# A change to a kernel

A Trainium2 kernel in Tile for eight cores. Each change is traced through the code before it is run; then its result is given, and at the end why.

## The inputs

From the reference program:

~~~python
D_MODEL = 1024
BATCH = 1
SEQ = 2048
DEPTH = 1
CHUNK = 64
LRU_WIDTH = 512
LRU_HEADS = 8
LRU_HEAD_DIM = LRU_WIDTH // LRU_HEADS
LRU_CONV_WIDTH = 4
LRU_C = 8.0
GMLP_WIDTH = 512
GMLP_GROUPS = 4
GMLP_GROUP_DIM = GMLP_WIDTH // GMLP_GROUPS
GMLP_BLOCK = 128
MIX_WIDTH = LRU_WIDTH + GMLP_WIDTH
IN_COLS = 2 * LRU_WIDTH + 2 * GMLP_WIDTH
D_FF = 3 * D_MODEL
FFN_CONV_WIDTH = 3
N_MOD = 6
EPS = 1e-6
kernel_name = "hybrid_rglru_gmlp_convffn_block"
_first_inputs = setup_float32
_narrow_inputs = setup_float32
~~~

The reference program's inputs, by name, type and shape, before any split over the cores:

~~~text
x: bfloat16 [1, 2048, 1024]
c: bfloat16 [1, 1024]
w_ada: bfloat16 [1, 1024, 6144]
b_ada: bfloat16 [1, 6144]
g_mix_pre: bfloat16 [1, 1024]
g_mix_post: bfloat16 [1, 1024]
w_in: bfloat16 [1, 1024, 2048]
conv_w: bfloat16 [1, 4, 512]
conv_b: bfloat16 [1, 512]
w_rgate: bfloat16 [1, 8, 64, 64]
b_rgate: bfloat16 [1, 8, 64]
w_igate: bfloat16 [1, 8, 64, 64]
b_igate: bfloat16 [1, 8, 64]
lru_a: bfloat16 [1, 512]
v_norm_g: bfloat16 [1, 512]
v_norm_b: bfloat16 [1, 512]
w_spatial: bfloat16 [1, 4, 128, 128]
b_spatial: bfloat16 [1, 4, 128]
g_lru_out: bfloat16 [1, 512]
g_gmlp_out: bfloat16 [1, 512]
w_out: bfloat16 [1, 1024, 1024]
g_ffn_pre: bfloat16 [1, 1024]
g_ffn_post: bfloat16 [1, 1024]
w_up: bfloat16 [1, 1024, 6144]
ffn_conv_w: bfloat16 [1, 3, 6144]
ffn_conv_b: bfloat16 [1, 6144]
w_down: bfloat16 [1, 3072, 1024]
~~~

## The kernel

This version passes the check below.

~~~python
import contextlib
from concourse import bass, mybir
from concourse.libnrt import (
    TRN2_NUM_CORES_PER_NODE,
    PhysicalAddress,
    get_dma_mask_from_physical,
    logical_to_physical_core_id,
)
from concourse.masks import make_identity
AF = mybir.ActivationFunctionType
OP = mybir.AluOpType
F32 = mybir.dt.float32
BF = mybir.dt.bfloat16
AX = mybir.AxisListType
ET = mybir.EngineType
EPS = 1e-6
ALL8 = ("core_a", "core_b", "hbm")
EARLY = 8
def input_shard_spec():
    return {"c": (None, ALL8), "w_ada": (None, ALL8, None)}
def kernel(tc, ins, outs):
    nc = tc.nc
    ins = {k: v[:] for k, v in ins.items()}
    out = outs[0][:][0]
    x = ins["x"][0]
    groups = [list(range(8))]
    w_in, w_out, w_up, w_down = (ins[k][0] for k in ("w_in", "w_out", "w_up", "w_down"))
    w_ada = ins["w_ada"][0]
    sync_dep = mybir.DependencyInfo(mybir.DependencyClass.Sync, mybir.DependencyReason.DATA)
    with (
        tc.sbuf_pool(name="const", bufs=1) as cp,
        tc.sbuf_pool(name="ring", bufs=8) as wp,
        tc.sbuf_pool(name="work", bufs=2) as tp,
        tc.psum_pool(name="ps", bufs=8) as pp,
        contextlib.ExitStack() as stack,
        tc.manual_schedule(engines={ET.PE, ET.Activation, ET.DVE, ET.Pool, ET.SP}),
    ):
        mp = stack.enter_context(tc.sbuf_pool(name="mid", bufs=1))
        def ps(shape=(128, 512), dt=F32):
            return pp.tile(list(shape), dt, tag="ps", name="ps")
        def rows(ap):
            return ap.flatten().rearrange("(r p) -> r p", p=128)
        V, A, P, T = nc.vector, nc.scalar, nc.gpsimd, nc.tensor
        flight = []
        def stream(dst, src, after=None):
            d = nc.sync.dma_start(out=dst, in_=src)
            if len(flight) >= 3:
                tc.add_manual_dep(d.ins, flight[-3], sync_dep, reason="bounded queue")
            if after is not None:
                tc.add_manual_dep(d.ins, after, sync_dep, reason="after a send")
            flight.append(d.ins.name)
        def kmaj(w, c0, after=None, nm="wk"):
            t = wp.tile([128, 8, 512], BF, tag="w", name=nm)
            src = w[:, c0 : c0 + 512].rearrange("(k p) c -> p k c", p=128)
            stream(t[:, 0:4, :], src[:, 0:4, :])
            stream(t[:, 4:8, :], src[:, 4:8, :], after)
            return t
        def rmaj(w, r0, after=None, nm="wr"):
            t = wp.tile([128, 4, 1024], BF, tag="w", name=nm)
            src = w[r0 : r0 + 512, :].rearrange("(k p) c -> p k c", p=128)
            stream(t[:, 0:2, :], src[:, 0:2, :])
            stream(t[:, 2:4, :], src[:, 2:4, :], after)
            return t
        ones = cp.tile([128, 512], BF, name="ones")
        V.memset(ones[:], 1.0)
        xb = cp.tile([128, 2, 1024], BF, name="xb")
        xh = mp.tile([4, 1024], BF, name="xh")
        spid = nc.sync.partition_id()
        for dst, row, n in ((xb[:, 1, :], spid * 256 + 128, 128), (xh[:], (spid * 256 + 2044) % 2048, 4),
                            (xb[:, 0, :], spid * 256, 128)):
            nc.sync.dma_start(out=dst, in_=x[bass.ds(row, n), :])
        c_t = cp.tile([128, 1], BF, name="c_t")
        A.dma_start(out=c_t[:], in_=ins["c"].rearrange("a p -> p a"))
        ada01 = mp.tile([128, 2048], BF, tag="m4a", name="ada01")
        A.dma_start(out=ada01[:, 0:1024], in_=w_ada[:, 0:1024])
        A.dma_start(out=ada01[:, 1024:2048], in_=w_ada[:, 1024:2048])
        la = cp.tile([128, 4], BF, name="la")
        A.dma_start(out=la[:], in_=ins["lru_a"][0].rearrange("(b p) -> p b", p=128))
        dum = cp.tile([128, 1], F32, name="dum")
        A.activation(dum[:], ones[:, 0:1], AF.Tanh)
        def rowset(names, eng, nm):
            n = sum(k for _, k in names)
            t = mp.tile([n, 128], BF, name=nm)
            off, pos = {}, 0
            for name, k in names:
                eng.dma_start(out=t[pos : pos + k, :], in_=rows(ins[name]))
                off[name] = pos
                pos += k
            return t, off
        pE, offE = rowset(
            [("b_ada", 48), ("g_mix_pre", 8), ("conv_w", 16), ("conv_b", 4), ("b_rgate", 4), ("b_igate", 4)], P, "pE"
        )
        parts, everys = [], []
        for i, n in enumerate((16, 8, 24)):
            parts.append(cp.tile([128, n], F32, name=f"part{i}"))
            everys.append(cp.tile([128, 8, n], F32, name=f"every{i}"))
        class Gather:
            def __init__(self, dst, name):
                self.dst = dst
                self.ctx = tc.collective(replica_groups=groups, shared_outs=[dst], sems=1, stream=name)
                self.cc = self.ctx.__enter__()
            def send(self, src):
                cc = self.cc
                (recv,) = cc.sems
                inc = cc.remote_dma_broadcast_einops(self.dst, src, remote_sem=recv, repeat="R p f -> S p R f")
                cc.wait_inc(recv, inc, acquire=[self.dst])
                self.ctx.__exit__(None, None, None)
        x_mod0 = Gather(everys[0][:], "mod0")
        ident = cp.tile([128, 128], BF, name="ident")
        make_identity(nc, ident[:])
        mhalf = cp.tile([128, 2], F32, name="mhalf")
        V.memset(mhalf[:], -0.5)
        mrow = cp.tile([128, 8], F32, name="mrow")
        V.memset(mrow[:], 1.0)
        V.memset(mrow[:, 0:1], 0.0)
        cA = cp.tile([128, 4, 9], F32, name="cA")
        cH = cp.tile([128, 4, 9], F32, name="cH")
        V.memset(cA[:], 0.0)
        V.memset(cH[:], 0.0)
        hall = cp.tile([128, 9, 16], BF, name="hall")
        V.memset(hall[:, 0, :], 0.0)
        wg = []
        for nm in ("w_rgate", "w_igate"):
            t = cp.tile([128, 4, 128], BF, name="bd_" + nm)
            V.memset(t[:], 0.0)
            wg.append(t)
        zeros = mp.tile([128, 256], F32, name="zeros")
        V.memset(zeros[:], 0.0)
        vpid = V.partition_id()
        mask = cp.tile([128, 1], F32, name="mask")
        V.tensor_copy(out=mask[:], in_=mrow[:, bass.ds(vpid, 1)])
        def tiny(nm, n=1, p=128, bufs=2):
            return tp.tile([p, n], F32, tag=nm, name=nm, bufs=bufs)
        def pw(dst, src):
            n = src.shape[-1]
            P.tensor_tensor(out=dst, in0=src, in1=mhalf[: src.shape[0], 0:n], op=OP.pow)
        def keep_busy(n):
            pw_ = ps()
            for _ in range(n):
                T.matmul(pw_[:], lhsT=ones[:, 0:128], rhs=ones[:], start=True, stop=True)
        keep_busy(5)
        cth = cp.tile([128, 1], F32, name="cth")
        A.activation(cth[:], c_t[:], AF.Tanh, scale=0.5)
        chalf = cp.tile([128, 1], F32, name="chalf")
        V.tensor_scalar(out=chalf[:], in0=c_t[:], scalar1=0.5, scalar2=None, op0=OP.mult)
        cact = cp.tile([128, 1], BF, name="cact")
        V.scalar_tensor_tensor(out=cact[:], in0=cth[:], scalar=1.0, in1=chalf[:], op0=OP.add, op1=OP.mult)
        def mod_mm(pm, src, b0, b1):
            for b in range(b0, b1):
                T.matmul(pm[:, b : b + 1], lhsT=src[:, b * 128 : (b + 1) * 128], rhs=cact[:], start=True, stop=True)
        pm0 = ps((128, 16))
        mod_mm(pm0, ada01, 0, 8)
        keep_busy(3)
        mod_mm(pm0, ada01, 8, 16)
        ab = cp.tile([128, 4], F32, name="ab")
        e = cp.tile([128, 4], F32, name="e")
        d = cp.tile([128, 4], F32, name="d")
        s = cp.tile([128, 4], F32, name="s")
        s2 = cp.tile([128, 4], F32, name="s2")
        acc = cp.tile([128, 4], F32, name="acc")
        relu = cp.tile([128, 4], F32, name="relu")
        sp = cp.tile([128, 4], F32, name="sp")
        sp2 = cp.tile([128, 4], F32, name="sp2")
        spm4 = cp.tile([128, 4], F32, name="spm4")
        def softplus():
            yield V.tensor_scalar(out=d[:], in0=e[:], scalar1=2.0, scalar2=None, op0=OP.add)
            yield V.reciprocal(out=d[:], in_=d[:])
            yield V.tensor_tensor(out=s[:], in0=e[:], in1=d[:], op=OP.mult)
            yield V.tensor_tensor(out=s2[:], in0=s[:], in1=s[:], op=OP.mult)
            yield V.tensor_scalar(out=acc[:], in0=s2[:], scalar1=1.0 / 15, scalar2=None, op0=OP.mult)
            for kk in (13, 11, 9, 7, 5, 3):
                yield V.scalar_tensor_tensor(
                    out=acc[:], in0=acc[:], scalar=1.0 / kk, in1=s2[:], op0=OP.add, op1=OP.mult
                )
            yield V.tensor_scalar(
                out=relu[:], in0=la[:], scalar1=-1.0, scalar2=0.0, op0=OP.mult, op1=OP.max
            )
            yield V.scalar_tensor_tensor(out=acc[:], in0=acc[:], scalar=1.0, in1=s[:], op0=OP.add, op1=OP.mult)
            yield V.scalar_tensor_tensor(
                out=sp[:], in0=acc[:], scalar=2.0, in1=relu[:], op0=OP.mult, op1=OP.add
            )
            yield V.tensor_scalar(out=sp2[:], in0=sp[:], scalar1=2.0, scalar2=None, op0=OP.mult)
            yield V.tensor_scalar(out=spm4[:], in0=sp[:], scalar1=-4.0, scalar2=None, op0=OP.mult)
        soft = softplus()
        def step(n):
            for _ in range(n):
                next(soft, None)
        xn = mp.tile([128, 2, 1024], BF, tag="m4b", name="xn")
        scr = tp.tile([128, 1024], BF, tag="scq", name="scq")
        xhs = mp.tile([4, 1024], BF, name="xhs")
        sah, sch, rh = tiny("sah"), tiny("sch"), tiny("rh")
        sums = {t: (tiny("sa"), tiny("sb"), tiny("sc"), tiny("r")) for t in (1, 0)}
        rx = {}
        def stat_a(t):
            sa, sb, sc, r = sums[t]
            A.activation(scr[:, 0:512], xb[:, t, 0:512], AF.Square, accum_out=sa[:])
            V.scalar_tensor_tensor(
                out=scr[:, 512:1024], in0=xb[:, t, 512:1024], scalar=1.0, in1=xb[:, t, 512:1024],
                op0=OP.mult, op1=OP.mult, accum_out=sb[:],
            )
        def stat_b(t):
            sa, sb, sc, r = sums[t]
            V.tensor_scalar(out=sc[:], in0=sb[:], scalar1=sa[:], scalar2=1024 * EPS, op0=OP.add, op1=OP.add)
            pw(r[:], sc[:])
            rx[t] = r
        def xnorm(t):
            V.tensor_scalar(
                out=xn[:, t, :], in0=xb[:, t, :], scalar1=rx[t][:], scalar2=32.0, op0=OP.mult, op1=OP.mult
            )
        stat_a(1)
        A.activation(xhs[:], xh[:], AF.Square, accum_out=sah[0:4])
        stat_b(1)
        p0_copy = V.tensor_copy(out=parts[0][:], in_=pm0[:, 0:16]).ins.name
        x_mod0.send(parts[0][:])
        x_mod1 = Gather(everys[1][:], "mod1")
        stat_a(0)
        A.activation(ab[:], la[:], AF.Abs)
        A.activation(e[:], ab[:], AF.Exp, scale=-1.0)
        V.tensor_scalar(out=sch[0:4], in0=sah[0:4], scalar1=1024 * EPS, scalar2=None, op0=OP.add)
        pw(rh[0:4], sch[0:4])
        xnorm(1)
        stat_b(0)
        step(1)
        V.tensor_scalar(out=xhs[:], in0=xh[:], scalar1=rh[0:4], scalar2=32.0, op0=OP.mult, op1=OP.mult)
        step(1)
        xnorm(0)
        cE = cp.tile([128, 84], F32, name="cE")
        ptE = ps((128, 84), BF)
        banks = [ps((128, 3, 260), BF) for _ in range(3)]
        def bank(k, lo, hi):
            return banks[k // 3][:, k % 3, lo:hi]
        def transp(t):
            for k in range(8):
                T.transpose(bank(k, 4 + t * 128, 132 + t * 128), xn[:, t, k * 128 : (k + 1) * 128], ident[:])
        transp(1)
        T.transpose(ptE[:], pE[:], ident[0:84, 0:84])
        A.copy(cE[:], ptE[:])
        for k in range(8):
            T.transpose(bank(k, 0, 4), xhs[:, k * 128 : (k + 1) * 128], ident[0:4, 0:4])
        sh1 = cp.tile([128, 16], F32, name="sh1")
        V.tensor_reduce(out=sh1[:], in_=everys[0][:].rearrange("p r f -> p f r"), axis=AX.X, op=OP.add)
        def colE(name, i=0, n=1):
            return cE[:, offE[name] + i : offE[name] + i + n]
        transp(0)
        keep_busy(1)
        dconv = mp.tile([128, 4, 4, 128], BF, name="dconv")
        def diag(b, eng):
            for k in range(4):
                w = colE("conv_w", 4 * k + b)
                if eng is V:
                    step(1)
                    V.tensor_scalar(out=dconv[:, b, k, :], in0=ident[:], scalar1=w, scalar2=None, op0=OP.mult)
                else:
                    A.activation(dconv[:, b, k, :], ident[:], AF.Copy, scale=w)
        S1 = cp.tile([128, 8], F32, name="S1")
        V.tensor_tensor(out=sh1[:], in0=sh1[:], in1=colE("b_ada", 0, 16), op=OP.add)
        V.scalar_tensor_tensor(
            out=S1[:], in0=sh1[:, 8:16], scalar=1.0, in1=colE("g_mix_pre", 0, 8), op0=OP.add, op1=OP.mult
        )
        hT = mp.tile([128, 8, 288], BF, name="hT")
        def modulate(eng, dst, src, k, S, sh):
            if eng is V:
                V.tensor_scalar(
                    out=dst, in0=src, scalar1=S[:, k : k + 1], scalar2=sh[:, k : k + 1], op0=OP.mult, op1=OP.add
                )
            else:
                A.activation(dst, src, AF.Identity, scale=S[:, k : k + 1], bias=sh[:, k : k + 1])
        KORD = (0, 3, 1, 2, 4, 5, 6, 7)
        for k in KORD:
            modulate(A if k // 3 == 1 else V, hT[:, k, 28:288], bank(k, 0, 260), k, S1, sh1)
            step(1)
        diag(0, V)
        diag(1, A)
        diag(2, A)
        win = {}
        t = wp.tile([128, 8, 512], BF, tag="w", name="win0")
        src0 = w_in[:, 0:512].rearrange("(k p) c -> p k c", p=128)
        stream(t[:, 0:4, :], src0[:, 0:4, :])
        stream(t[:, 4:6, :], src0[:, 4:6, :], p0_copy)
        stream(t[:, 6:8, :], src0[:, 6:8, :])
        win[0] = t
        for i, nm in enumerate(("w_rgate", "w_igate")):
            wv = ins[nm][0].rearrange("(b two) i j -> two i b j", two=2)
            for h in range(2):
                nc.sync.dma_start(out=wg[i][h * 64 : h * 64 + 64, :, h * 64 : h * 64 + 64], in_=wv[h])
        ada2 = mp.tile([128, 1024], BF, name="ada2")
        stream(ada2[:], w_ada[:, 2048:3072])
        win[3] = kmaj(w_in, 1536, None, "win3")
        win[2] = kmaj(w_in, 1024, None, "win2")
        win[1] = kmaj(w_in, 512, None, "win1")
        wout = {}
        wout[0] = rmaj(w_out, 0, None, "wout0")
        wsp = mp.tile([128, 4, 128], BF, name="wsp")
        P.dma_start(out=wsp[:], in_=ins["w_spatial"][0].rearrange("g i j -> i g j"))
        vnb = mp.tile([128, 512], BF, name="vnb")
        P.dma_start(out=vnb[:], in_=ins["v_norm_b"].broadcast_to([128, 512]))
        bsp = mp.tile([1, 512], BF, name="bsp")
        P.dma_start(out=bsp[:], in_=ins["b_spatial"].rearrange("a g i -> a (g i)"))
        pL, offL = rowset(
            [("g_mix_post", 8), ("g_ffn_pre", 8), ("g_ffn_post", 8), ("g_lru_out", 4), ("g_gmlp_out", 4),
             ("v_norm_g", 4)], P, "pL",
        )
        pb = mp.tile([96, 128], BF, name="pb")
        pc = mp.tile([96, 128], BF, name="pc")
        fcw = rows(ins["ffn_conv_w"])
        P.dma_start(out=pb[:], in_=fcw[0:96, :])
        P.dma_start(out=pc[0:48, :], in_=fcw[96:144, :])
        P.dma_start(out=pc[48:96, :], in_=rows(ins["ffn_conv_b"]))
        av = mp.tile([128, 4, 256], F32, name="av")
        qv = mp.tile([128, 4, 256], F32, name="qv")
        hl = mp.tile([128, 4, 256], F32, name="hl")
        Ac = mp.tile([128, 4, 256], F32, name="Ac")
        carry = cp.tile([128, 2, 4], F32, name="carry")
        pz, zbs, pxs, xcbs, pgs, tis = {}, {}, {}, {}, {}, {}
        def z_mm(b, lo=0, hi=8):
            if lo == 0:
                pz[b] = ps((128, 259))
            for k in KORD[lo:hi]:
                T.matmul(
                    pz[b][:], lhsT=win[0][:, k, b * 128 : (b + 1) * 128], rhs=hT[:, k, 29:288],
                    start=(k == 0), stop=(k == 7),
                )
        def z_out(b):
            zbs[b] = tp.tile([128, 259], BF, tag="zb", name="zb", bufs=3)
            V.tensor_copy(out=zbs[b][:, 3:259], in_=pz[b][:, 3:259])
            V.tensor_scalar(out=zbs[b][:, 0:3], in0=pz[b][:, 0:3], scalar1=mask[:], scalar2=None, op0=OP.mult)
        def conv_mm(b):
            pxs[b] = ps((128, 256))
            for k in range(4):
                T.matmul(
                    pxs[b][:], lhsT=dconv[:, b, k, :], rhs=zbs[b][:, k : k + 256], start=(k == 0), stop=(k == 3)
                )
        def conv_out(b):
            xcbs[b] = tp.tile([128, 256], BF, tag="xcb", name="xcb", bufs=4)
            V.tensor_scalar(out=xcbs[b][:], in0=pxs[b][:], scalar1=colE("conv_b", b), scalar2=None, op0=OP.add)
        def gates_mm(b):
            pgs[b] = ps((128, 2, 256))
            for i in range(2):
                row = offE[("b_rgate", "b_igate")[i]] + b
                T.matmul(
                    pgs[b][:, i, :], lhsT=pE[:], rhs=ident[0:84, row : row + 1].broadcast_to([84, 256]),
                    start=True, stop=False,
                )
                T.matmul(pgs[b][:, i, :], lhsT=wg[i][:, b, :], rhs=xcbs[b][:], start=False, stop=True)
        def gate_act(b):
            tri = tp.tile([128, 2, 256], F32, tag="tri", name="tri")
            A.activation(tri[:], pgs[b][:], AF.Tanh, scale=0.5)
            A.activation(av[:, b, :], tri[:, 0, :], AF.Exp, scale=spm4[:, b : b + 1], bias=spm4[:, b : b + 1])
            A.activation(qv[:, b, :], tri[:, 0, :], AF.Tanh, scale=sp2[:, b : b + 1], bias=sp2[:, b : b + 1])
            tis[b] = tri
        def gate_in(b):
            ti = tis[b][:, 1, :]
            if b < 3:
                P.tensor_tensor(out=ti, in0=ti, in1=xcbs[b][:], op=OP.mult)
                P.tensor_tensor(out=hl[:, b, :], in0=ti, in1=xcbs[b][:], op=OP.add)
            else:
                V.scalar_tensor_tensor(out=hl[:, b, :], in0=ti, scalar=1.0, in1=xcbs[b][:], op0=OP.add, op1=OP.mult)
        def gate_vec(b):
            V.scalar_tensor_tensor(
                out=hl[:, b, :], in0=av[:, b, :], scalar=1.0, in1=hl[:, b, :], op0=OP.add, op1=OP.mult
            )
        def decay_scan(b):
            V.tensor_tensor_scan(
                out=Ac[:, b, :], data0=av[:, b, :], data1=zeros[:], initial=1.0, op0=OP.mult, op1=OP.add
            )
        uT = mp.tile([128, 2, 4, 128], BF, name="uT")
        gT = mp.tile([128, 2, 4, 128], BF, name="gT")
        vn = mp.tile([128, 2, 512], BF, name="vn")
        pv, pu, pg = {}, {}, {}
        def v_mm(t, k0=0, k1=8):
            if k0 == 0:
                pv[t] = ps()
            for k in range(k0, k1):
                T.matmul(
                    pv[t][:], lhsT=hT[:, k, 32 + t * 128 : 160 + t * 128], rhs=win[3][:, k, :],
                    start=(k == 0), stop=(k == 7),
                )
        def c_mm(dst, t, w):
            dst[t] = ps((128, 4, 128))
            for b in range(4):
                for k in range(8):
                    T.matmul(
                        dst[t][:, b, :], lhsT=w[:, k, b * 128 : (b + 1) * 128],
                        rhs=hT[:, k, 32 + t * 128 : 160 + t * 128], start=(k == 0), stop=(k == 7),
                    )
        def colL(name, i=0, n=1):
            return cL[:, offL[name] + i : offL[name] + i + n]
        wsT = mp.tile([128, 4, 128], BF, name="wsT")
        Tb = mp.tile([128, 4, 128], F32, name="Tb")
        cL = cp.tile([128, 36], F32, name="cL")
        fcol = cp.tile([128, 192], F32, name="fcol")
        call = cp.tile([128, 8, 8], F32, name="call")
        gcs = {}
        def mod_cols(i, b0, n, name):
            m = cp.tile([128, n], F32, name=name)
            V.tensor_reduce(out=m[:], in_=everys[i][:].rearrange("p r f -> p f r"), axis=AX.X, op=OP.add)
            V.tensor_tensor(out=m[:], in0=m[:], in1=colE("b_ada", b0, n), op=OP.add)
            return m
        def gate_cols(nm, m):
            gcs[nm] = cp.tile([128, 8], BF, name="gc" + nm)
            V.scalar_tensor_tensor(
                out=gcs[nm][:], in0=m, scalar=32.0, in1=colL(nm, 0, 8), op0=OP.mult, op1=OP.mult
            )
        def gate_rows(nm, G):
            for half in range(2):
                pG = ps()
                for k in range(4):
                    kk = half * 4 + k
                    T.matmul(
                        pG[:, k * 128 : (k + 1) * 128], lhsT=gcs[nm][:, kk : kk + 1].broadcast_to([128, 128]),
                        rhs=ident[:], start=True, stop=True,
                    )
                A.copy(G[:, half * 512 : (half + 1) * 512], pG[:])
        z_mm(0, 0, 4)
        z_mm(1, 0, 4)
        z_mm(0, 4, 8)
        z_mm(1, 4, 8)
        z_out(0)
        step(20)
        z_mm(2, 0, 4)
        conv_mm(0)
        z_out(1)
        conv_out(0)
        z_mm(2, 4, 8)
        gates_mm(0)
        conv_mm(1)
        gate_act(0)
        diag(3, V)
        conv_out(1)
        z_mm(3, 0, 4)
        gates_mm(1)
        z_out(2)
        gate_act(1)
        conv_mm(2)
        z_mm(3, 4, 8)
        conv_out(2)
        z_out(3)
        gates_mm(2)
        gate_act(2)
        conv_mm(3)
        gate_in(0)
        decay_scan(0)
        conv_out(3)
        gate_in(1)
        pm1 = ps((128, 8))
        gates_mm(3)
        gate_act(3)
        gate_in(2)
        mod_mm(pm1, ada2, 0, 8)
        ptL = ps((128, 36), BF)
        T.transpose(ptL[:], pL[:], ident[0:36, 0:36])
        pt = ps((128, 192), BF)
        T.transpose(pt[:, 0:96], pb[:], ident[0:96, 0:96])
        T.transpose(pt[:, 96:192], pc[:], ident[0:96, 0:96])
        ptW = ps((128, 4, 128), BF)
        for g in range(4):
            T.transpose(ptW[:, g, :], wsp[:, g, :], ident[:])
        gate_vec(0)
        decay_scan(1)
        V.tensor_copy(out=parts[1][:], in_=pm1[:, 0:8])
        x_mod1.send(parts[1][:])
        x_carry = Gather(call[:], "carry")
        v_mm(1)
        gate_vec(1)
        decay_scan(2)
        gate_vec(2)
        gate_in(3)
        decay_scan(3)
        gate_vec(3)
        V.tensor_copy(out=carry[:, 0, :], in_=Ac[:, :, 255])
        V.tensor_copy(out=wsT[:], in_=ptW[:])
        P.memset(wsT[64:128, :, 0:64], 0.0)
        V.tensor_copy(out=cL[:], in_=ptL[:])
        for b in range(0, 4, 2):
            A.activation(qv[:, b : b + 2, :], qv[:, b : b + 2, :], AF.Sqrt, scale=0.25)
        A.copy(fcol[:], pt[:])
        c_mm(pu, 1, win[2])
        def bx(b):
            (P if b > 1 else V).tensor_tensor(out=hl[:, b, :], in0=hl[:, b, :], in1=qv[:, b, :], op=OP.mult)
        def state_scan(b):
            V.tensor_tensor_scan(
                out=hl[:, b, :], data0=av[:, b, :], data1=hl[:, b, :], initial=0.0, op0=OP.mult, op1=OP.add
            )
        md1 = mod_cols(1, 16, 8, "md1")
        gate_cols("g_mix_post", md1[:])
        bx(2)
        bx(3)
        bx(0)
        bx(1)
        for b in range(4):
            state_scan(b)
        h_copy = V.tensor_copy(out=carry[:, 1, :], in_=hl[:, :, 255]).ins.name
        c_mm(pg, 1, win[1])
        pT = ps((128, 4, 128))
        for g in range(4):
            T.matmul(pT[:, g, :], lhsT=vnb[:, g * 128 : (g + 1) * 128], rhs=wsT[:, g, :], start=True, stop=False)
            T.matmul(pT[:, g, :], lhsT=ones[0:1, 0:128], rhs=bsp[:, g * 128 : (g + 1) * 128], start=False, stop=True)
        v_mm(0)
        c_mm(pu, 0, win[2])
        gv, mv, rvs = {}, {}, {}
        def v_stats(t):
            gv[t] = tp.tile([128, 512], F32, tag="gv", name="gv")
            A.activation(gv[t][:], pv[t][:], AF.Gelu_apprx_tanh)
            st = tp.tile([128, 6], F32, tag="st", name="st")
            V.bn_stats(out=st[:], in_=gv[t][:])
            mv[t] = tp.tile([128, 2], F32, tag="mv", name="mv")
            V.bn_aggr(out=mv[t][:], in_=st[:])
            ve = tiny("ve")
            V.tensor_scalar(out=ve[:], in0=mv[t][:, 1:2], scalar1=EPS, scalar2=None, op0=OP.add)
            rvs[t] = tiny("rv")
            pw(rvs[t][:], ve[:])
        def v_norm(t):
            V.tensor_scalar(
                out=vn[:, t, :], in0=gv[t][:], scalar1=mv[t][:, 0:1], scalar2=rvs[t][:], op0=OP.subtract, op1=OP.mult
            )
        yb = mp.tile([128, 8, 2, 128], BF, tag="m4b", name="yb")
        ysq = mp.tile([128, 8, 2, 128], BF, tag="m4a", name="ysq")
        hin = cp.tile([128, 4], F32, name="hin")
        sms = {}
        def gmlp_mm(t):
            sms[t] = ps((128, 4, 128))
            for g in range(4):
                T.matmul(
                    sms[t][:, g, :], lhsT=vn[:, t, g * 128 : (g + 1) * 128], rhs=wsT[:, g, :], start=True, stop=True
                )
        def gmlp(t):
            sm = tp.tile([128, 4, 128], BF, tag="h", name="sm")
            for g in range(4):
                V.scalar_tensor_tensor(
                    out=sm[:, g, :], in0=sms[t][:, g, :], scalar=colL("v_norm_g", g), in1=Tb[:, g, :],
                    op0=OP.mult, op1=OP.add,
                )
            yield
            V.tensor_tensor(out=yb[:, 4:8, t, :], in0=sm[:], in1=uT[:, t], op=OP.mult)
            A.activation(ysq[:, 4:8, t, :], yb[:, 4:8, t, :], AF.Square)
            yield
        def lru_out(t):
            h = tp.tile([128, 4, 128], BF, tag="h", name="h")
            for b in range(4):
                V.scalar_tensor_tensor(
                    out=h[:, b, :], in0=Ac[:, b, t * 128 : t * 128 + 128], scalar=hin[:, b : b + 1],
                    in1=hl[:, b, t * 128 : t * 128 + 128], op0=OP.mult, op1=OP.add,
                )
            yield
            V.tensor_tensor(out=yb[:, 0:4, t, :], in0=h[:], in1=gT[:, t], op=OP.mult)
            A.activation(ysq[:, 0:4, t, :], yb[:, 0:4, t, :], AF.Square)
            yield
        x_carry.send(carry[:].rearrange("p a b -> p (a b)"))
        x_mod2 = Gather(everys[2][:], "mod2")
        wout[1] = wp.tile([128, 4, 1024], BF, tag="w", name="wout1")
        src1 = w_out[512:1024, :].rearrange("(k p) c -> p k c", p=128)
        stream(wout[1][:, 0:2, :], src1[:, 0:2, :], h_copy)
        stream(wout[1][:, 2:4, :], src1[:, 2:4, :])
        ada35 = wp.tile([128, 3072], BF, tag="w", name="ada35")
        stream(ada35[:], w_ada[:, 3072:6144])
        wup = {}
        for j in range(6):
            for q in range(2):
                wup[j, q] = kmaj(w_up, q * 3072 + j * 512, None, "wup")
        wdn = [rmaj(w_down, j * 512, None, "wdn") for j in range(6)]
        def row_scale(eng, part, b):
            g = colL(("g_lru_out", "g_gmlp_out")[part], b)
            if eng is V:
                V.tensor_scalar(out=wout[part][:, b, :], in0=wout[part][:, b, :], scalar1=g, scalar2=None, op0=OP.mult)
            else:
                A.activation(wout[part][:, b, :], wout[part][:, b, :], AF.Copy, scale=g)
        v_stats(1)
        row_scale(A, 0, 0)
        A.activation(gT[:, 1], pg[1][:], AF.Gelu_apprx_tanh)
        A.activation(uT[:, 1], pu[1][:], AF.Gelu_apprx_tanh)
        A.copy(Tb[:], pT[:])
        G1 = cp.tile([128, 1024], BF, name="G1")
        gate_rows("g_mix_post", G1)
        row_scale(A, 0, 1)
        row_scale(A, 0, 2)
        cS = cp.tile([128, 4, 9], F32, name="cS")
        V.tensor_copy(out=cA[:, :, 1:9], in_=call[:, :, 0:4].rearrange("p r b -> p b r"))
        V.tensor_copy(out=cH[:, :, 1:9], in_=call[:, :, 4:8].rearrange("p r b -> p b r"))
        def fl(t):
            return t[:].rearrange("p b r -> p (b r)")
        V.tensor_tensor_scan(out=fl(cS), data0=fl(cA), data1=fl(cH), initial=0.0, op0=OP.mult, op1=OP.add)
        V.tensor_copy(out=hin[:].unsqueeze(2), in_=cS[:, :, bass.ds(vpid, 1)])
        list(lru_out(1))
        v_norm(1)
        gmlp_mm(1)
        row_scale(V, 0, 3)
        row_scale(V, 1, 0)
        row_scale(V, 1, 1)
        list(gmlp(1))
        row_scale(V, 1, 2)
        row_scale(V, 1, 3)
        v_stats(0)
        A.activation(uT[:, 0], pu[0][:], AF.Gelu_apprx_tanh)
        x2 = cp.tile([128, 2, 1024], F32, name="x2")
        xn2 = cp.tile([128, 2, 1024], BF, name="xn2")
        h2T = cp.tile([128, 8, 288], BF, name="h2T")
        wo = {}
        def wo_mm(t, part):
            if t not in wo:
                wo[t] = (ps((128, 2)), {})
            pss, banks_ = wo[t]
            for half in range(2):
                p_ = ps()
                for b in range(4):
                    T.matmul(
                        p_[:], lhsT=yb[:, part * 4 + b, t, :],
                        rhs=wout[part][:, b, half * 512 : half * 512 + 512], start=(b == 0), stop=(b == 3),
                    )
                banks_[part, half] = p_
                if half == 0:
                    for b in range(4):
                        T.matmul(
                            pss[:, part : part + 1], lhsT=ysq[:, part * 4 + b, t, :], rhs=ones[:, 0:1],
                            start=(b == 0), stop=(b == 3),
                        )
        H = (slice(0, 512), slice(512, 1024))
        def wo_norm(t, G, p0, p1):
            pss, banks_ = wo[t]
            yo = tp.tile([128, 1024], BF, tag="yob", name="yo")
            yq = tp.tile([128, 1024], BF, tag="yq", name="yq")
            ss = tiny("ss", 2)
            rys = {}
            def ry_of(part):
                ssy, rys[part] = tiny(f"ssy{part}"), tiny(f"ry{part}")
                V.tensor_scalar(
                    out=ssy[:], in0=pss[:, part : part + 1], scalar1=1.0 / 512, scalar2=EPS, op0=OP.mult, op1=OP.add
                )
                pw(rys[part][:], ssy[:])
            ry_of(p0)
            for half in range(2):
                A.activation(yo[:, H[half]], banks_[p0, half][:], AF.Copy, scale=rys[p0][:])
            yield
            ry_of(p1)
            yield
            for half in range(2):
                V.scalar_tensor_tensor(
                    out=yo[:, H[half]], in0=banks_[p1, half][:], scalar=rys[p1][:], in1=yo[:, H[half]],
                    op0=OP.mult, op1=OP.add,
                )
            yield
            for half in range(2):
                sc_ = tp.tile([128, 512], BF, tag="sc_", name="sc_")
                A.activation(sc_[:], yo[:, H[half]], AF.Square, accum_out=ss[:, half : half + 1])
            yield
            for half in range(2):
                V.tensor_tensor(out=yq[:, H[half]], in0=yo[:, H[half]], in1=G[:, H[half]], op=OP.mult)
            s1, ro = tiny("s1"), tiny("ro")
            V.tensor_scalar(
                out=s1[:], in0=ss[:, 0:1], scalar1=ss[:, 1:2], scalar2=1024 * EPS, op0=OP.add, op1=OP.add
            )
            pw(ro[:], s1[:])
            yield
            ss3 = tiny("ss3", 2)
            scq = tp.tile([128, 1024], BF, tag="scq", name="scq")
            for half in range(2):
                V.scalar_tensor_tensor(
                    out=x2[:, t, H[half]], in0=yq[:, H[half]], scalar=ro[:], in1=xb[:, t, H[half]],
                    op0=OP.mult, op1=OP.add,
                )
            yield
            for half in range(2):
                A.activation(scq[:, H[half]], x2[:, t, H[half]], AF.Square, accum_out=ss3[:, half : half + 1])
            yield
            s3, r2, r32 = tiny("s3"), tiny("r2"), tiny("r32")
            V.tensor_scalar(
                out=s3[:], in0=ss3[:, 0:1], scalar1=ss3[:, 1:2], scalar2=1024 * EPS, op0=OP.add, op1=OP.add
            )
            pw(r2[:], s3[:])
            yield
            V.tensor_scalar(out=r32[:], in0=r2[:], scalar1=32.0, scalar2=None, op0=OP.mult)
            V.tensor_scalar(
                out=xn2[:, t, 0:512], in0=x2[:, t, 0:512], scalar1=r2[:], scalar2=32.0, op0=OP.mult, op1=OP.mult
            )
            A.activation(xn2[:, t, 512:1024], x2[:, t, 512:1024], AF.Copy, scale=r32[:])
            yield
        def h2(t):
            for half in range(2):
                bank_ = ps((128, 4, 128), BF)
                for k in range(4):
                    kk = half * 4 + k
                    T.transpose(bank_[:, k, :], xn2[:, t, kk * 128 : (kk + 1) * 128], ident[:])
                for k in range(4):
                    kk = half * 4 + k
                    modulate((V, A)[half], h2T[:, kk, 32 + t * 128 : 160 + t * 128], bank_[:, k, :], kk, S2, sh2)
        c_mm(pg, 0, win[1])
        wo_mm(1, 0)
        n1 = wo_norm(1, G1, 0, 1)
        next(n1)
        wo_mm(1, 1)
        lru0 = lru_out(0)
        A.activation(gT[:, 0], pg[0][:], AF.Gelu_apprx_tanh)
        next(lru0)
        next(n1)
        v_norm(0)
        pm2 = ps((128, 24))
        mod_mm(pm2, ada35, 0, 24)
        V.tensor_copy(out=parts[2][:], in_=pm2[:, 0:24])
        next(n1)
        x_mod2.send(parts[2][:])
        x_halo = Gather(hall[:, 1:9, :], "halo")
        next(n1)
        next(lru0, None)
        gmlp_mm(0)
        next(n1)
        gmlp0 = gmlp(0)
        next(gmlp0)
        wo_mm(0, 0)
        next(n1)
        next(gmlp0, None)
        n0 = wo_norm(0, G1, 0, 1)
        next(n1)
        wo_mm(0, 1)
        next(n0)
        md = mod_cols(2, 24, 24, "md")
        S2 = cp.tile([128, 8], F32, name="S2")
        V.scalar_tensor_tensor(
            out=S2[:], in0=md[:, 8:16], scalar=1.0, in1=colL("g_ffn_pre", 0, 8), op0=OP.add, op1=OP.mult
        )
        sh2 = md[:, 0:8]
        next(n1)
        next(n0)
        next(n1)
        h2(1)
        hs_ = cp.tile([128, 8, 2], BF, name="hs_")
        V.tensor_copy(out=hs_[:], in_=h2T[:, :, 286:288])
        x_halo.send(hs_[:].rearrange("p a b -> p (a b)"))
        next(n0)
        next(n0)
        gate_cols("g_ffn_post", md[:, 16:24])
        act = cp.tile([128, 24, 256], BF, name="act")
        ub = cp.tile([128, EARLY, 2, 258], BF, name="ub")
        def up_mm(f, q, c0, n):
            pf = ps((128, n))
            for k in (0, 4, 1, 5, 2, 6, 3, 7):
                T.matmul(
                    pf[:], lhsT=wup[f // 4, q][:, k, (f % 4) * 128 : (f % 4 + 1) * 128],
                    rhs=h2T[:, k, 30 + c0 : 30 + c0 + n], start=(k == 0), stop=(k == 7),
                )
            return pf
        def up_keep(f, c0, n):
            for q in range(2):
                pf = up_mm(f, q, c0, n)
                A.copy(ub[:, f, q, c0 : c0 + n], pf[:])
        def taps(f, srcs, own=None):
            halves = []
            for q in range(2):
                fb = q * 24 + f
                u = srcs[q]
                cv = own[q] if own else tp.tile([128, 256], F32, tag=f"cv{q}", name="cv")
                A.activation(
                    cv[:], u[:, 2:258], AF.Identity, scale=fcol[:, 96 + fb : 97 + fb],
                    bias=fcol[:, 144 + fb : 145 + fb],
                )
                co = own[2 + q] if own else tp.tile([128, 256], BF, tag=f"co{q}", name="co")
                def tap(eng, dst, j):
                    w = fcol[:, j * 48 + fb : j * 48 + fb + 1]
                    if eng is V:
                        V.scalar_tensor_tensor(
                            out=dst[:], in0=u[:, j : j + 256], scalar=w, in1=cv[:], op0=OP.mult, op1=OP.add
                        )
                    else:
                        pr = own[5 + j]
                        P.tensor_tensor(out=pr[:], in0=u[:, j : j + 256], in1=w.broadcast_to([128, 256]), op=OP.mult)
                        P.tensor_tensor(out=dst[:], in0=pr[:], in1=cv[:], op=OP.add)
                eng = P if own and q else V
                tap(eng, cv, 1)
                tap(eng, co, 0)
                halves.append(co)
            def finish():
                ge = own[4] if own else tp.tile([128, 256], BF, tag="ge", name="ge")
                A.activation(ge[:], halves[0][:], AF.Gelu_apprx_tanh)
                P.tensor_tensor(out=act[:, f, :], in0=ge[:], in1=halves[1][:], op=OP.mult)
            return finish
        for f in range(EARLY):
            up_keep(f, 130, 128)
            next(n0, None)
        for _ in n0:
            pass
        h2(0)
        V.tensor_copy(
            out=h2T[:, :, 30:32],
            in_=hall[:, bass.ds(vpid, 1), :].rearrange("p r (k c) -> p (r k) c", k=8),
        )
        for f in range(EARLY):
            up_keep(f, 0, 130)
        stack.close()
        lp = stack.enter_context(tc.sbuf_pool(name="late", bufs=1, reuse_waits="tile"))
        gats = [
            [lp.tile([128, n_, 1024], BF, name=f"gat{t}_{k}") for k, n_ in enumerate((1,) * 7)]
            for t in range(2)
        ]
        fo = lp.tile([128, 2, 1024], BF, name="fo")
        G2 = lp.tile([128, 1024], BF, name="G2")
        yof = [lp.tile([128, 1024], F32, name=f"yof{t}") for t in range(2)]
        gate_rows("g_ffn_post", G2)
        own_ = [lp.tile([128, 256], d_, name=f"own{i}") for i, d_ in enumerate((F32, F32, BF, BF, BF, F32, F32))]
        pend = None
        kept = list(range(EARLY))
        for i, f in enumerate(range(EARLY, 24)):
            todo = [taps(f, [up_mm(f, q, 0, 258) for q in range(2)])]
            if kept and i % 2 == 0:
                g = kept.pop(0)
                todo.append(taps(g, [ub[:, g, q, :] for q in range(2)], own_))
            for p_ in pend or ():
                p_()
            pend = todo
        for p_ in pend:
            p_()
        assert not kept
        chunks = [(0, 512), (512, 256), (768, 256)]
        FORD = list(range(EARLY, 24)) + list(range(EARLY))
        def down(t):
            pd = []
            for c0, n in chunks:
                p_ = ps((128, n))
                for f in FORD:
                    T.matmul(
                        p_[:], lhsT=act[:, f, t * 128 : t * 128 + 128], rhs=wdn[f // 4][:, f % 4, c0 : c0 + n],
                        start=(f == FORD[0]), stop=(f == FORD[-1]),
                    )
                pd.append(p_)
            return pd
        def final(t, pd):
            yo = yof[t]
            ss = tiny("ssf", 3)
            for i, (c0, n) in enumerate(chunks):
                sc_ = tp.tile([128, 512], BF, tag="sc_", name="sc_")
                A.activation(sc_[:, 0:n], pd[i][:], AF.Square, accum_out=ss[:, i : i + 1])
                V.tensor_tensor(out=yo[:, c0 : c0 + n], in0=pd[i][:], in1=G2[:, c0 : c0 + n], op=OP.mult)
                if i == 1:
                    sab = tiny("sab")
                    V.tensor_scalar(
                        out=sab[:], in0=ss[:, 0:1], scalar1=ss[:, 1:2], scalar2=1024 * EPS, op0=OP.add, op1=OP.add
                    )
            s1, ro = tiny("s1"), tiny("ro")
            V.tensor_tensor(out=s1[:], in0=ss[:, 2:3], in1=sab[:], op=OP.add)
            pw(ro[:], s1[:])
            for half in range(2):
                hs = slice(half * 512, (half + 1) * 512)
                V.scalar_tensor_tensor(
                    out=fo[:, t, hs], in0=yo[:, hs], scalar=ro[:], in1=x2[:, t, hs], op0=OP.mult, op1=OP.add
                )
        def open_gather(t):
            ctx = tc.collective(
                replica_groups=groups, shared_outs=[g_[:] for g_ in gats[t]], sems=7, stream=f"gather{t}"
            )
            return ctx, ctx.__enter__()
        def gather(t, ctx, cc):
            ov = out.rearrange("(r t p) d -> t p r d", r=8, p=128)[t]
            for arm in tc.SwitchCoreId([ET.Pool, ET.SP], n=512):
                rank = arm.logical % 8
                if rank == 0:
                    nc.sync.dma_start(out=ov[:, 0, :], in_=fo[:, t, :])
                    cc.wait_entry_barrier(synchronizes=[g_[:] for g_ in gats[t]])
                    for i in (0, 1, 3, 4, 5, 2, 6):
                        cc.wait_inc(cc.sems[i], 8, acquire=[gats[t][i][:]])
                        nc.sync.dma_start(out=ov[:, i + 1, :], in_=gats[t][i][:, 0, :])
                else:
                    phys0 = logical_to_physical_core_id(
                        (arm.logical - rank) % TRN2_NUM_CORES_PER_NODE, arm.node_id_4, trn_type="TRN2"
                    )
                    mask_ = get_dma_mask_from_physical(arm.pa.phys, phys0)
                    eng = [e_ for e_ in range(16) if mask_ >> e_ & 1]
                    assert len(eng) >= 8
                    pa0 = PhysicalAddress.from_phys(phys0, node_id=arm.node_id_4)
                    i = rank - 1
                    cc.remote_dma(
                        gats[t][i][:, 0, :], fo[:, t, :], remote_sem=cc.sems[i],
                        pid=pa0.pnc, routing_id=pa0.rid, dma_engine_mask=sum(1 << e_ for e_ in eng[:8]),
                    )
            ctx.__exit__(None, None, None)
        for t in range(2):
            opened = open_gather(t)
            pd = down(t)
            final(t, pd)
            gather(t, *opened)
~~~

## The check

Each version is built for the chip and then run in the instruction-level simulator with its race detector on. The run must end, and the outputs must be finite and agree with the reference within bounds. A version can fail by a data race, a semaphore race, a deadlock, NaN or inf, wrong values, a read of memory that it has not written, or a refusal by the build. The simulator fills memory that was never written with NaN and refuses most reads of bytes that still belong to an earlier tile. Tile gives a tile its slot at its first write; tiles of one tag take their slots in the order in which the code first writes them, while other ready work may be reordered; a deadlock over slots is found when the kernel is built.

## Change 1, to the kernel above

~~~diff
--- before.py
+++ after.py
@@ -496,7 +496,6 @@
             T.matmul(pT[:, g, :], lhsT=vnb[:, g * 128 : (g + 1) * 128], rhs=wsT[:, g, :], start=True, stop=False)
             T.matmul(pT[:, g, :], lhsT=ones[0:1, 0:128], rhs=bsp[:, g * 128 : (g + 1) * 128], start=False, stop=True)
         v_mm(0)
-        c_mm(pu, 0, win[2])
         gv, mv, rvs = {}, {}, {}
         def v_stats(t):
             gv[t] = tp.tile([128, 512], F32, tag="gv", name="gv")
@@ -569,10 +568,9 @@
         A.activation(gT[:, 1], pg[1][:], AF.Gelu_apprx_tanh)
         A.activation(uT[:, 1], pu[1][:], AF.Gelu_apprx_tanh)
         A.copy(Tb[:], pT[:])
-        G1 = cp.tile([128, 1024], BF, name="G1")
-        gate_rows("g_mix_post", G1)
         row_scale(A, 0, 1)
         row_scale(A, 0, 2)
+        G1 = cp.tile([128, 1024], BF, name="G1")
         cS = cp.tile([128, 4, 9], F32, name="cS")
         V.tensor_copy(out=cA[:, :, 1:9], in_=call[:, :, 0:4].rearrange("p r b -> p b r"))
         V.tensor_copy(out=cH[:, :, 1:9], in_=call[:, :, 4:8].rearrange("p r b -> p b r"))
@@ -584,13 +582,11 @@
         v_norm(1)
         gmlp_mm(1)
         row_scale(V, 0, 3)
+        list(gmlp(1))
         row_scale(V, 1, 0)
         row_scale(V, 1, 1)
-        list(gmlp(1))
         row_scale(V, 1, 2)
         row_scale(V, 1, 3)
-        v_stats(0)
-        A.activation(uT[:, 0], pu[0][:], AF.Gelu_apprx_tanh)
         x2 = cp.tile([128, 2, 1024], F32, name="x2")
         xn2 = cp.tile([128, 2, 1024], BF, name="xn2")
         h2T = cp.tile([128, 8, 288], BF, name="h2T")
@@ -682,35 +678,39 @@
                 for k in range(4):
                     kk = half * 4 + k
                     modulate((V, A)[half], h2T[:, kk, 32 + t * 128 : 160 + t * 128], bank_[:, k, :], kk, S2, sh2)
-        c_mm(pg, 0, win[1])
         wo_mm(1, 0)
         n1 = wo_norm(1, G1, 0, 1)
+        gate_rows("g_mix_post", G1)
+        v_stats(0)
         next(n1)
         wo_mm(1, 1)
+        c_mm(pg, 0, win[1])
         lru0 = lru_out(0)
+        next(n1)
+        v_norm(0)
+        next(n1)
+        next(n1)
         A.activation(gT[:, 0], pg[0][:], AF.Gelu_apprx_tanh)
+        c_mm(pu, 0, win[2])
+        gmlp_mm(0)
+        pm2 = ps((128, 24))
+        mod_mm(pm2, ada35, 0, 24)
+        A.activation(uT[:, 0], pu[0][:], AF.Gelu_apprx_tanh)
+        next(n1)
+        V.tensor_copy(out=parts[2][:], in_=pm2[:, 0:24])
+        x_mod2.send(parts[2][:])
+        x_halo = Gather(hall[:, 1:9, :], "halo")
         next(lru0)
         next(n1)
-        v_norm(0)
-        pm2 = ps((128, 24))
-        mod_mm(pm2, ada35, 0, 24)
-        V.tensor_copy(out=parts[2][:], in_=pm2[:, 0:24])
-        next(n1)
-        x_mod2.send(parts[2][:])
-        x_halo = Gather(hall[:, 1:9, :], "halo")
         next(n1)
         next(lru0, None)
-        gmlp_mm(0)
-        next(n1)
+        wo_mm(0, 0)
+        n0 = wo_norm(0, G1, 0, 1)
         gmlp0 = gmlp(0)
         next(gmlp0)
-        wo_mm(0, 0)
-        next(n1)
         next(gmlp0, None)
-        n0 = wo_norm(0, G1, 0, 1)
-        next(n1)
+        next(n0)
         wo_mm(0, 1)
-        next(n0)
         md = mod_cols(2, 24, 24, "md")
         S2 = cp.tile([128, 8], F32, name="S2")
         V.scalar_tensor_tensor(
@@ -718,8 +718,8 @@
         )
         sh2 = md[:, 0:8]
         next(n1)
+        next(n1)
         next(n0)
-        next(n1)
         h2(1)
         hs_ = cp.tile([128, 8, 2], BF, name="hs_")
         V.tensor_copy(out=hs_[:], in_=h2T[:, :, 286:288])
@@ -774,22 +774,23 @@
         for f in range(EARLY):
             up_keep(f, 130, 128)
             next(n0, None)
-        for _ in n0:
-            pass
-        h2(0)
-        V.tensor_copy(
-            out=h2T[:, :, 30:32],
-            in_=hall[:, bass.ds(vpid, 1), :].rearrange("p r (k c) -> p (r k) c", k=8),
-        )
+            if f == EARLY - 2:
+                for _ in n0:
+                    pass
+                h2(0)
+                V.tensor_copy(
+                    out=h2T[:, :, 30:32],
+                    in_=hall[:, bass.ds(vpid, 1), :].rearrange("p r (k c) -> p (r k) c", k=8),
+                )
         for f in range(EARLY):
             up_keep(f, 0, 130)
         stack.close()
         lp = stack.enter_context(tc.sbuf_pool(name="late", bufs=1, reuse_waits="tile"))
         gats = [
-            [lp.tile([128, n_, 1024], BF, name=f"gat{t}_{k}") for k, n_ in enumerate((1,) * 7)]
+            [lp.tile([128, n_, 512], BF, name=f"gat{t}_{k}") for k, n_ in enumerate((3, 2, 2, 3, 2, 1, 1))]
             for t in range(2)
         ]
-        fo = lp.tile([128, 2, 1024], BF, name="fo")
+        fos = [[lp.tile([128, 512], BF, name=f"fo{t}_{h_}") for h_ in range(2)] for t in range(2)]
         G2 = lp.tile([128, 1024], BF, name="G2")
         yof = [lp.tile([128, 1024], F32, name=f"yof{t}") for t in range(2)]
         gate_rows("g_ffn_post", G2)
@@ -798,7 +799,7 @@
         kept = list(range(EARLY))
         for i, f in enumerate(range(EARLY, 24)):
             todo = [taps(f, [up_mm(f, q, 0, 258) for q in range(2)])]
-            if kept and i % 2 == 0:
+            if kept and i % 3 == 0:
                 g = kept.pop(0)
                 todo.append(taps(g, [ub[:, g, q, :] for q in range(2)], own_))
             for p_ in pend or ():
@@ -806,21 +807,35 @@
             pend = todo
         for p_ in pend:
             p_()
-        assert not kept
+        def kept_rest():
+            for g in kept:
+                taps(g, [ub[:, g, q, :] for q in range(2)], own_)()
+            sq_ = tiny("sq_")
+            A.activation(sq_[:], G2[:, 0:1], AF.Square)
+            A.activation(sq_[:], sq_[:], AF.Sqrt)
         chunks = [(0, 512), (512, 256), (768, 256)]
         FORD = list(range(EARLY, 24)) + list(range(EARLY))
+        LATE = 24 - EARLY
         def down(t):
-            pd = []
-            for c0, n in chunks:
-                p_ = ps((128, n))
-                for f in FORD:
+            pd = [ps((128, n)) for _, n in chunks]
+            def mm(i, fs):
+                c0, n = chunks[i]
+                for f in fs:
                     T.matmul(
-                        p_[:], lhsT=act[:, f, t * 128 : t * 128 + 128], rhs=wdn[f // 4][:, f % 4, c0 : c0 + n],
+                        pd[i][:], lhsT=act[:, f, t * 128 : t * 128 + 128], rhs=wdn[f // 4][:, f % 4, c0 : c0 + n],
                         start=(f == FORD[0]), stop=(f == FORD[-1]),
                     )
-                pd.append(p_)
+            if t == 0:
+                for i in range(3):
+                    mm(i, FORD[:LATE])
+                kept_rest()
+                for i in range(3):
+                    mm(i, FORD[LATE:])
+            else:
+                for i in range(3):
+                    mm(i, FORD)
             return pd
-        def final(t, pd):
+        def final(t, pd, send=None):
             yo = yof[t]
             ss = tiny("ssf", 3)
             for i, (c0, n) in enumerate(chunks):
@@ -833,16 +848,17 @@
                         out=sab[:], in0=ss[:, 0:1], scalar1=ss[:, 1:2], scalar2=1024 * EPS, op0=OP.add, op1=OP.add
                     )
             s1, ro = tiny("s1"), tiny("ro")
-            V.tensor_tensor(out=s1[:], in0=ss[:, 2:3], in1=sab[:], op=OP.add)
-            pw(ro[:], s1[:])
+            A.activation(s1[:], ss[:, 2:3], AF.Sqrt, bias=sab[:])
+            V.reciprocal(out=ro[:], in_=s1[:])
             for half in range(2):
                 hs = slice(half * 512, (half + 1) * 512)
                 V.scalar_tensor_tensor(
-                    out=fo[:, t, hs], in0=yo[:, hs], scalar=ro[:], in1=x2[:, t, hs], op0=OP.mult, op1=OP.add
-                )
+                    out=fos[t][half][:], in0=yo[:, hs], scalar=ro[:], in1=x2[:, t, hs], op0=OP.mult, op1=OP.add
+                )
+        GROUPS = [(0, (0, 1, 3)), (0, (4, 5)), (0, (2, 6)), (1, (0, 1, 3)), (1, (4, 5)), (1, (2,)), (1, (6,))]
         def open_gather(t):
             ctx = tc.collective(
-                replica_groups=groups, shared_outs=[g_[:] for g_ in gats[t]], sems=7, stream=f"gather{t}"
+                replica_groups=groups, shared_outs=[g_[:] for g_ in gats[t]], sems=len(GROUPS), stream=f"gather{t}"
             )
             return ctx, ctx.__enter__()
         def gather(t, ctx, cc):
@@ -850,11 +866,18 @@
             for arm in tc.SwitchCoreId([ET.Pool, ET.SP], n=512):
                 rank = arm.logical % 8
                 if rank == 0:
-                    nc.sync.dma_start(out=ov[:, 0, :], in_=fo[:, t, :])
+                    for half in range(2):
+                        nc.sync.dma_start(out=ov[:, 0, half * 512 : half * 512 + 512], in_=fos[t][half][:])
                     cc.wait_entry_barrier(synchronizes=[g_[:] for g_ in gats[t]])
-                    for i in (0, 1, 3, 4, 5, 2, 6):
-                        cc.wait_inc(cc.sems[i], 8, acquire=[gats[t][i][:]])
-                        nc.sync.dma_start(out=ov[:, i + 1, :], in_=gats[t][i][:, 0, :])
+                    for (half, who), g_, sem in zip(GROUPS, gats[t], cc.sems):
+                        cc.wait_inc(sem, 8 * len(who), acquire=[g_[:]])
+                        for j, i in enumerate(who):
+                            if j and who[j - 1] == i - 1:
+                                continue
+                            n_ = 1 + (i + 1 in who)
+                            nc.sync.dma_start(
+                                out=ov[:, i + 1 : i + 1 + n_, half * 512 : half * 512 + 512], in_=g_[:, j : j + n_, :]
+                            )
                 else:
                     phys0 = logical_to_physical_core_id(
                         (arm.logical - rank) % TRN2_NUM_CORES_PER_NODE, arm.node_id_4, trn_type="TRN2"
@@ -863,11 +886,14 @@
                     eng = [e_ for e_ in range(16) if mask_ >> e_ & 1]
                     assert len(eng) >= 8
                     pa0 = PhysicalAddress.from_phys(phys0, node_id=arm.node_id_4)
-                    i = rank - 1
-                    cc.remote_dma(
-                        gats[t][i][:, 0, :], fo[:, t, :], remote_sem=cc.sems[i],
-                        pid=pa0.pnc, routing_id=pa0.rid, dma_engine_mask=sum(1 << e_ for e_ in eng[:8]),
-                    )
+                    for half in range(2):
+                        for k, (h_, who) in enumerate(GROUPS):
+                            if h_ == half and rank - 1 in who:
+                                cc.remote_dma(
+                                    gats[t][k][:, who.index(rank - 1), :], fos[t][half][:], remote_sem=cc.sems[k],
+                                    pid=pa0.pnc, routing_id=pa0.rid,
+                                    dma_engine_mask=sum(1 << e_ for e_ in eng[:8]),
+                                )
             ctx.__exit__(None, None, None)
         for t in range(2):
             opened = open_gather(t)
~~~

### Trace

1. The hunks in order.
- `c_mm(pu, 0, win[2])` leaves its early place (one `ps` bank, ring tile `win2`).
- `gate_rows("g_mix_post", G1)`, `v_stats(0)` and the `uT[:, 0]` Gelu move later; `list(gmlp(1))` moves earlier.
- The stretch from `wo_mm(1, 0)` to `h2(1)` is reordered: generators `n1`, `n0`, `lru0`, `gmlp0`, banks, and `x_mod2.send`.
- `h2(0)` and the halo copy move inside the EARLY loop, at f = 6.
- `gats` become half-width tiles of 3,2,2,3,2,1,1 rows; `fo` becomes four `fos`.
- Kept taps go from every second trip to every third, the rest to `kept_rest`, with a new tag `sq_`.
- `down(0)` is split in two passes; `final` uses Sqrt and reciprocal.
- `GROUPS` defines the semaphores, waits and DMAs of the final gather.

2. Generator counts. `wo_norm` has nine yields. `n1` advances: 1 after `v_stats(0)`, 2 before `v_norm(0)`, 3 and 4 after it, 5 before the `parts[2]` copy, 6 and 7 around `next(lru0)`, 8 and 9 before `h2(1)`. The ninth writes `xn2[:, 1]`, which `h2(1)` transposes. A bare `next` never meets the end. `n0`: 1 before `wo_mm(0, 1)`, 2 before `h2(1)`, 3 and 4 after the halo send, 5 to 9 at f = 0 to 4, exhausted at f = 5 with the default `None`. `xn2[:, 0]` is written before `h2(0)` at f = 6.

3. Are the inputs of each stage written first? Stage 3 of `n1` needs `banks_[1, half]`: `wo_mm(1, 1)` stands after advance 1. Stage 5 needs `G1`: `gate_rows` stands before advance 1, and `G1` is now created above it. `n0` advance 1 needs only part 0, written by `wo_mm(0, 0)`; advance 2 reads `pss[:, 1:2]`, after `wo_mm(0, 1)`. `wo_mm(0, 0)` follows `next(lru0, None)`, which writes `yb[:, 0:4, 0]` and `ysq`; `wo_mm(0, 1)` follows both advances of `gmlp0`. `gmlp_mm(0)` reads `vn[:, 0]` from `v_norm(0)`, after `v_stats(0)`. `gT[:, 0]` precedes the second half of `lru0`, `uT[:, 0]` precedes `gmlp0`. All hold.

4. Could the eight PSUM slots lock? Number the first writes: pv1 0, pu1 1, pg1 2, pT 3, pv0 4, sms1 5, p_(1,0,h0) 6, pss1 7, p_(1,0,h1) 8, pG 9 and 10, p_(1,1) 11 and 12, pg0 13, pu0 14, sms0 15, pm2 16, p_(0,0,h0) 17, pss0 18, p_(0,0,h1) 19, p_(0,1) 20 and 21, `h2(1)` 22 and 23, `up_keep` from 24. Counting as if the slots were taken in rotation:
- 12 needs pv0: `v_stats(0)` is earlier.
- 13 needs sms1: `gmlp(1)` is earlier.
- 14 needs tile 6, read at advance 1.
- 15 needs pss1, last read at advance 2.
- 16 needs tile 8, advance 1; 17 and 18 need the pG copies.
- 19 and 20 need 11 and 12, advance 3.
- 21, 22 and 23 need pg0, pu0 and sms0, read by the Gelus and by `next(gmlp0)`.
- 24 to 29 need pm2, the `n0` tiles; p_(0,1) was read at advance 3 of `n0`, before the loop.

Every release is an instruction earlier in code order, so no cycle forms here.

5. The ring of eight `w` tiles: win0, win3, win2, win1, wout0, wout1, ada35, wup(0,0) fill it. wup(0,1) follows win0, wup(1,0) win3, wup(1,1) win1, wup(2,0) win2. win2 is now read later than the `kmaj` calls in code. Does PE need anything queued behind wup(1,1) on SP before `c_mm(pu, 0, win[2])`? It needs wout0 and wout1, both streamed ahead; ada35 is ahead as well. The carry exchange was sent before the streams of wout1 and ada35 in the code. win1 already had this shape, with `c_mm(pg, 0, win[1])` after the streams. No path leads back to SP.

6. `pss0` column 0 is now read by VectorE around PE's write of column 1 with `start=True`. The Trainium skill's PSUM page says that clearing takes bits, not data, over the bank, and same-bank accesses of two engines must be ordered; this is one tile, so the bank-level dependency orders them. Column 0's group is finished, so nothing of it is lost.

7. `h2(0)` at f = 6 writes `h2T` columns 32..159, the halo copy 30..31. `up_keep(7, 130, 128)` reads 160..287: disjoint. `up_keep(f, 0, 130)` reads 30..159 afterwards. `x_halo.send` is earlier on all cores, so the halo copy waits on nothing behind it.

8. Kept taps: i = 0,3,6,9,12,15 pop g = 0..5; 6 and 7 remain. `kept_rest` runs them through `own_` one at a time and calls `finish` at once. In `down(0)`, LATE = 16: the first pass covers f = 8..23 with start at 8, then `kept_rest`, then 0..7 with stop at 7. `act[:, 6]` and `act[:, 7]` are written before that pass reads them. The three groups open together are three `ps` tiles, thus three banks, so no `start` clears another. Five other slots stay free, and the taps take no bank.

9. `sq_` is a 4-byte column, written by Square of `G2` then Sqrt in place; `G2` was filled by `gate_rows`. `s1 = Sqrt(ss2 + sab)`, `ro = 1/s1`: `sab` already holds 1024·EPS plus two sums, so the value equals the old power of -0.5. The bias is a [128,1] fp32 SBUF column; the operands are legal. Space: gats 2·14·512·2 = 28672 bytes, before 14·1024·2 = 28672; `fos` 4096, `fo` 4096. Only `sq_` grows.

10. Gather. Rank 1 (i = 0) sends half 0 to group 0 row 0, half 1 to group 3 row 0. Rank 4 (i = 3): row 2 of groups 0 and 3. Rank 7 (i = 6): group 2 row 1, then group 6 row 0. Could a wait pass early with three senders on one semaphore? Each send uses eight engines, as before, giving 8; the wait is `8 * len(who)` = 24, 16, 16, 24, 16, 8, 8. Only the full sum satisfies each, and the Trainium skill's DMA page says the full count means all data landed. Each t has its own stream.

11. Output copies for (0, 1, 3): j = 0 copies rows 1..2 from `g_[:, 0:2]`; j = 1 is skipped; j = 2 copies row 4 from row 2. (4, 5) gives rows 5..6; (2, 6) gives 3 and 7. Half 1 gives 1..2, 4, 5..6, 3, 7. With row 0 all eight are covered once in both halves, shapes equal. The entry barrier still names all tiles.

12. The internals of `remote_dma` issued twice in one arm are not printed; every visible count is consistent. The riskiest new access is the read of the shared group tiles, closed by `cc.wait_inc(sem, 8 * len(who), acquire=[g_[:]])`. The late reading of win2 is next, and no SP dependency closes a loop. The forecast is that the version passes.

Verdict before the run: it passes the check (chance of passing: 83 in 100).

### Result

The version passed the check.

## Why change 1 passed

A near version read memory that it had not written, or went out of bounds:

~~~text
concourse.bass_interp.WorkerFailure: Worker process crashed during simulation: 1 (exit code 1), 2 (exit code 1), 3 (exit code 1), 4 (exit code 1), 5 (exit code 1), 6 (exit code 1), 7 (exit code 1), 8 (exit code 1)
Worker 1 raised RuntimeError: Attempt to read data for sbuf tensor act_1052 (id: 172) accessed memory that's uninitialized
(The other workers' errors are in this exception's `raised`, and on stderr.)
~~~

From that version to this one:

~~~diff
--- before.py
+++ after.py
@@ -806,5 +806,12 @@
                 p_()
             pend = todo
-        pend += [lambda: None]
+        for p_ in pend:
+            p_()
+        def kept_rest():
+            for g in kept:
+                taps(g, [ub[:, g, q, :] for q in range(2)], own_)()
+            sq_ = tiny("sq_")
+            A.activation(sq_[:], G2[:, 0:1], AF.Square)
+            A.activation(sq_[:], sq_[:], AF.Sqrt)
         chunks = [(0, 512), (512, 256), (768, 256)]
         FORD = list(range(EARLY, 24)) + list(range(EARLY))
@@ -822,4 +829,5 @@
                 for i in range(3):
                     mm(i, FORD[:LATE])
+                kept_rest()
                 for i in range(3):
                     mm(i, FORD[LATE:])
@@ -891,13 +899,4 @@
             opened = open_gather(t)
             pd = down(t)
-            if t == 0:
-                for g in kept:
-                    pend.append(taps(g, [ub[:, g, q, :] for q in range(2)], own_))
-                    for p_ in pend:
-                        p_()
-                    pend = []
-                sq_ = tiny("sq_")
-                A.activation(sq_[:], G2[:, 0:1], AF.Square)
-                A.activation(sq_[:], sq_[:], AF.Sqrt)
             final(t, pd)
             gather(t, *opened)
~~~

The place most easily broken is `down(0)`, which reads every slice of `act` while two of the eight kept blocks are still unfinished. Trips i = 0, 3, 6, 9, 12, 15 pop g = 0 to 5. After the loop, `pend` holds the finishers of f = 23 and g = 5, and `kept` holds 6 and 7. `for p_ in pend: p_()` writes `act[:, 23]` and `act[:, 5]` before `down` is called. The first pass reads f = 8 to 23. `kept_rest()` then writes slices 6 and 7, ahead of `mm(i, FORD[LATE:])`, which reads 0 to 7.

The near version put `pend += [lambda: None]` where the drain stands, and ran the finishers and the taps of 6 and 7 only after `pd = down(t)`. Its matmuls therefore stood ahead of the writers of slices 23, 5, 6 and 7. The message says a read of `act_1052` "accessed memory that's uninitialized". It names no slice; likely it is `act[:, 23]`, the last of the first chunk's `FORD[:LATE]`.

The rule comes from the message and the code: a slice that the same core writes and reads must be written by an instruction that stands earlier in the code than its reader, since the dependency that Tile draws for a read reaches back only to writes traced before it.

On a chip. No chip run of this version is shown, and a pass in the simulator leaves that open.

The trace in hindsight. The forecast was right. Step 8 decided it: six pops, 6 and 7 left, and `kept_rest` before the second pass. It did not quote the drain `for p_ in pend: p_()`, which closes slices 23 and 5.

Step 2 is false in "6 and 7 around `next(lru0)`": both advances come after `next(lru0)` and before `next(lru0, None)`. No conclusion rests on it.

The other counts hold: nine yields, tiles 0 to 23, 28672 bytes, waits of 24, 16, 16, 24, 16, 8 and 8. Step 12 left the internals of `remote_dma` issued twice in one arm open; the pass settles that for the simulator only. The bank reuse in step 4 and the late read of `win2` in step 5 are questions of slots, and a deadlock over slots is found when the kernel is built, so the accepted build settles them.

To carry over. When deferred finishers or postponed blocks are moved around a consuming loop, list each slice the consumer reads, name the line that writes it, and check that this line, the last drain of the pending list included, stands before the read.
